# A change to a kernel

A Trainium2 kernel in Tile. Each change is traced through the code before it is run; then its result is given, and at the end why.

## The inputs

From the reference program:

~~~python
D_MODEL = 2048
BATCH = 1
SEQ = 256
DEPTH = 2
N_A_LAYERS = max(DEPTH // 2, 1)
N_B_LAYERS = DEPTH - N_A_LAYERS
SSM_EXPAND = 2
D_INNER = SSM_EXPAND * D_MODEL
SSM_HEAD_DIM = 64
SSM_HEADS = D_INNER // SSM_HEAD_DIM
SSM_GROUPS = 8
D_STATE = 128
D_CONV = 4
CHUNK = 128
GN = SSM_GROUPS * D_STATE
CONV_DIM = D_INNER + 2 * GN
D_IN_PROJ = D_INNER + CONV_DIM + SSM_HEADS
ATT_HEAD_DIM = 64
ATT_HEADS = D_MODEL // ATT_HEAD_DIM
KV_HEADS = 4
Q_PER_KV = ATT_HEADS // KV_HEADS
Q_WIDTH = ATT_HEADS * ATT_HEAD_DIM
KV_WIDTH = KV_HEADS * ATT_HEAD_DIM
WINDOW = 128
ROT_DIM = ATT_HEAD_DIM // 4
ROPE_THETA = 500000.0
ALPHA = (2.0 * DEPTH) ** 0.25
BETA = (8.0 * DEPTH) ** -0.25
EPS = 1e-5
kernel_name = "yoco_mamba2_swa_sink_hybrid"
~~~

The reference program's inputs, by name, type and shape:

~~~text
x: float32 [1, 256, 2048]
positions: int32 [1, 256]
ln_g: float32 [2, 2048]
ln_b: float32 [2, 2048]
a_w_in: float32 [1, 2048, 10304]
a_conv_w: float32 [1, 4, 6144]
a_conv_b: float32 [1, 6144]
a_dt_bias: float32 [1, 64]
a_log: float32 [1, 64]
a_d: float32 [1, 64]
a_norm_w: float32 [1, 4096]
a_w_out: float32 [1, 4096, 2048]
kv_w: float32 [2048, 512]
kv_b: float32 [512]
b_w_in: float32 [1, 2048, 4096]
b_q_bias: float32 [1, 2048]
b_sinks: float32 [1, 32]
b_w_out: float32 [1, 2048, 2048]
~~~

## The kernel

This version passes the check below.

~~~python
import math
from contextlib import ExitStack
import concourse.bass as bass
import concourse.tile as tile
from concourse import mybir
from concourse._compat import with_exitstack
F32 = mybir.dt.float32
F32R = mybir.dt.float32r
I32 = mybir.dt.int32
AF = mybir.ActivationFunctionType
ALU = mybir.AluOpType
AX = mybir.AxisListType
P = 128
S = 256
D = 2048
KT = D // P
NG = 8
DI = 4096
KT2 = DI // P
NHD = 64
EPS = 1e-5
NR, NH, NL = 5, 4, 4
AHEAD = 2
TD, TS, CB0, TR0, Y0, CB1 = 5, 5, 8, 9, 10, 5
NORM_AT = 11
NFIRST = 2
FIRST = [(0, 2), (2, 4), (4, 6), (6, 9), (9, 12), (12, 16)]
ZPRI = 200
PRE = 1
CPRI = 0
OUT_AT = [[], [6, 7, 8, 9]] + [[3, 5, 7, 9]] * 5 + [[7]]
BLOCKS = list(range(10))
BLOCKS0 = [6, 7, 8, 9, 0, 1, 2, 3, 4, 5]
CB_AT, TR_AT, NSM = 3, 4, 7
B_ORDER = [("q", 0), ("g", 0), ("q", 1), ("g", 1), ("o", 0), ("q", 2), ("g", 2), ("o", 1),
           ("q", 3), ("g", 3), ("o", 2), ("o", 3)]
ALPHA = (2.0 * 2) ** 0.25
NEG = -1.0e30
TWO_PI = 2.0 * math.pi
CW1 = 6.28125
CW2 = 0.00193500518798828125
CW3 = TWO_PI - CW1 - CW2
ROUND = 12582912.0
QUANT = 1536.0
PC_CONV = 0
PC_D = PC_CONV + 48 * 5
PC_NW = PC_D + 32
PC_DTB = PC_NW + 32
PC_ALOG = PC_DTB + 1
PC_END = PC_ALOG + 1
@with_exitstack
def trunk(ctx: ExitStack, tc: tile.TileContext, A: dict, out: bass.AP, dbg=None):
    nc = tc.nc
    PSUM = bass.MemoryType.PSUM
    def pool(name, bufs=1, side=None, space=None, stack=ctx):
        kw = {"space": space} if space is not None else {}
        return stack.enter_context(
            tc.tile_pool(name=name, bufs=bufs, side=side, reuse_waits="tile", **kw)
        )
    cst = pool("cst")
    wp = pool("wp")
    mm_ps = pool("mm_ps", space=PSUM)
    ax_ps = pool("ax_ps", space=PSUM)
    dram = pool("dram", space=bass.MemoryType.DRAM)
    uid = [0]
    def nm(s):
        uid[0] += 1
        return f"{s}_{uid[0]}"
    def mm_tile():
        return mm_ps.tile([P, 512], F32, tag="mm", name=nm("mm"), bufs=4)
    def ax_tile():
        return ax_ps.tile([P, 512], F32, tag="ax", name=nm("ax"), bufs=4)
    cc = cst.tile([P, 896], F32, tag="cc", name="cc")
    ident = cc[:, 0:128]
    ones = cc[:, 128:256]
    mask_ssd = cc[:, 256:640]
    mask_a1 = cc[:, 640:896]
    mask_a0 = cc[:, 768:896]
    pc = cst.tile([P, PC_END], F32, tag="pc", name="pc")
    eps_t = cst.tile([P, 1], F32, tag="eps", name="eps_t")
    nc.gpsimd.memset(eps_t[:], EPS)
    class Unit:
        __slots__ = ("h", "l")
    def split_tiles(at):
        return [
            wp.tile([P, 2112], F32R, tag=tag, name=nm(tag), bufs=n)[:, at : at + 2048]
            for tag, n in (("wh", NH), ("wl", NL))
        ]
    def load_unit(src, at=0):
        u = Unit()
        hi, lo = split_tiles(at)
        raws = []
        for c in range(2):
            raw = wp.tile([P, 1024], F32, tag="wr", name=nm("wr"), bufs=NR)
            nc.sync.dma_start(raw[:], src[:, c * 1024 : (c + 1) * 1024])
            raws.append(raw)
        for c in range(2):
            sl = slice(c * 1024, (c + 1) * 1024)
            nc.scalar.activation(hi[:, sl], raws[c][:], AF.Copy)
            nc.vector.tensor_tensor(lo[:, sl], raws[c][:], hi[:, sl].bitcast(F32), ALU.subtract)
        u.h = hi
        u.l = lo
        return u
    def load_first(ss):
        us = [Unit() for _ in ss]
        for u in us:
            u.h, u.l = split_tiles(0)
        xraws = [
            ap.tile([P, 6, S], F32, tag="e", name=nm("xraw"), bufs=2),
            ap.tile([P, 6, S], F32, tag="e", name=nm("xraw"), bufs=2),
            ap.tile([P, 4, S], F32, tag="yz", name=nm("xraw"), bufs=1),
        ]
        for k0, k1 in FIRST:
            n = k1 - k0
            sl = slice(k0 * P, k1 * P)
            xraw = xraws[k0 // 6][:, k0 % 6 : k0 % 6 + n, :]
            for i, u in enumerate(us):
                raw = wp.tile([P, 1024], F32, tag="wr", name=nm("wr"), bufs=NR)[:, : n * P]
                nc.sync.dma_start(raw, ss[i][:, sl])
                if i == 0:
                    nc.sync.dma_start(xraw, A["xt"][:, k0:k1, :])
                nc.scalar.activation(u.h[:, sl], raw, AF.Copy)
                nc.vector.tensor_tensor(u.l[:, sl], raw, u.h[:, sl].bitcast(F32), ALU.subtract)
                if i == 0:
                    nc.scalar.activation(xH(k0, k1), xraw, AF.Copy)
                    nc.vector.tensor_tensor(xL(k0, k1), xraw, xH(k0, k1).bitcast(F32), ALU.subtract)
        return us
    srcs = [A["wdt"]]
    def wo_srcs(name, j):
        return [A[name][j * 4 + i] for i in range(4)]
    for g in range(NG):
        for b in range(10):
            srcs.append(A["wa"][g * 10 + b])
            if g > 0 and b in OUT_AT[g]:
                srcs.append(A["wo"][(g - 1) * 4 + OUT_AT[g].index(b)])
        if g > 0:
            srcs += [A["wo"][(g - 1) * 4 + i] for i in range(len(OUT_AT[g]), 4)]
    srcs += wo_srcs("wo", NG - 1) + [A["wkv"][i] for i in range(4)]
    shifted = set()
    for what, j in B_ORDER:
        if what == "g":
            shifted.update(range(len(srcs), len(srcs) + 4))
        srcs += wo_srcs({"q": "wq", "g": "wg", "o": "wb"}[what], j)
    units = []
    used = [0]
    def next_unit():
        if not units:
            units.extend(load_first(srcs[:NFIRST]))
            nc.sync.dma_start(pc[:], A["pc"])
        while len(units) < min(used[0] + 1 + AHEAD, len(srcs)):
            if len(units) == 5:
                nc.sync.dma_start(cc[:], A["cc"])
            if len(units) in (8, 9):
                i = len(units) - 8
                nc.sync.dma_start(xr[:, i, :], A["xk"][:, i, :])
                nc.scalar.activation(xr[:, i, :], xr[:, i, :], AF.Copy, scale=ALPHA)
            units.append(load_unit(srcs[len(units)], 16 if len(units) in shifted else 0))
        used[0] += 1
        return units[used[0] - 1]
    def mac(ps, ah, al, bh, bl, first, last):
        nc.tensor.matmul(ps, ah, bh, start=first, stop=False)
        nc.tensor.matmul(ps, ah, bl, start=False, stop=False)
        nc.tensor.matmul(ps, al, bh, start=False, stop=last)
    pending = []
    def later(n, fn):
        pending.append([n, fn])
    def tick():
        ready = []
        for it in list(pending):
            it[0] -= 1
            if it[0] <= 0:
                pending.remove(it)
                ready.append(it[1])
        for fn in ready:
            fn()
    def drain():
        while pending:
            tick()
    xp = pool("xp", side="right")
    xr = xp.tile([P, 2 * D + 120], F32, tag="xr", name="xr")[:, : 2 * D].rearrange("p (h d) -> p h d", h=2)
    a_stack = ExitStack()
    yp = pool("yp", stack=a_stack)
    w_stack = ExitStack()
    ap = pool("ap", stack=w_stack)
    class Split:
        def __init__(self, name, first, at0, at1):
            gap = (at1 - at0) % 256 // 4
            t = ap.tile([P, KT * S + 128], F32R, tag=name, name=name)
            a = at0 // 4
            b = a + first * S + gap
            self.first = first
            self.parts = [
                t[:, a : a + first * S].rearrange("p (k s) -> p k s", s=S),
                t[:, b : b + (KT - first) * S].rearrange("p (k s) -> p k s", s=S),
            ]
        def __call__(self, k0, k1):
            i = int(k0 >= self.first)
            assert i or k1 <= self.first
            o = self.first * i
            return self.parts[i][:, k0 - o : k1 - o, :]
    xH = Split("xH", 2, 0, 192)
    xL = Split("xL", 2, 64, 192)
    def out_unit(aH, aL, h, u, nb, first, rms=None):
        ps = mm_tile()
        hs = slice(h * P, (h + 1) * P)
        for k in range(4):
            ks = slice(k * 512, (k + 1) * 512)
            nc.tensor.matmul(ps[:], aH[:, k, hs], u.h[:, ks], start=k == 0, stop=False)
            nc.tensor.matmul(ps[:], aL[:, k, hs], u.h[:, ks], start=False, stop=False)
            nc.tensor.matmul(ps[:], aH[:, k, hs], u.l[:, ks], start=False, stop=k == 3)
        v = xr[:, h, nb * 512 : (nb + 1) * 512]
        if first:
            nc.vector.scalar_tensor_tensor(v, v, ALPHA, ps[:], ALU.mult, ALU.add)
        elif rms is not None:
            nc.vector.scalar_tensor_tensor(v, ps[:], rms[:, h : h + 1], v, ALU.mult, ALU.add)
        else:
            nc.vector.tensor_tensor(v, v, ps[:], ALU.add)
    def out_last(aH, aL, rms, stats, done):
        us = []
        for nb in range(4):
            us.append(next_unit())
            out_unit(aH, aL, 0, us[nb], nb, False, rms)
            stats(0, nb)
            if nb == 0:
                out_unit(aH, aL, 1, us[nb], nb, False, rms)
                stats(1, nb)
        done(0)
        for nb in range(1, 4):
            out_unit(aH, aL, 1, us[nb], nb, False, rms)
            stats(1, nb)
        done(1)
    def gemm_ws(us):
        pss = [mm_tile() for _ in us]
        for k0, k1 in FIRST:
            for ps, u in zip(pss, us):
                for k in range(k0, k1):
                    ks = slice(k * P, (k + 1) * P)
                    mac(
                        ps[:, :S], u.h[:, ks], u.l[:, ks], xH(k, k + 1)[:, 0, :], xL(k, k + 1)[:, 0, :],
                        k == 0, k == KT - 1,
                    )
        return pss
    dtx = ap.tile([P, 2, NHD], F32, tag="dtx", name="dtx")
    rtk = ap.tile([P, 2, 2 * NHD], F32, tag="rtk", name="rtk")
    rscr = dram.tile([P, S], F32, tag="rscr", name="rscr")
    def make_dt(ps):
        f = [ap.tile([P, S], F32, tag="sm", name=nm("f"), bufs=NSM) for _ in range(7)]
        u, e, rec, z, w, q, dt = [x[:] for x in f]
        nc.scalar.activation(u, ps[:, :S], AF.Identity, bias=pc[:, PC_DTB : PC_DTB + 1])
        nc.scalar.activation(e, u, AF.Abs)
        nc.scalar.activation(e, e, AF.Exp, scale=-1.0)
        aneg = ap.tile([P, 1], F32, tag="aneg", name="aneg")
        nc.scalar.activation(aneg[:], pc[:, PC_ALOG : PC_ALOG + 1], AF.Exp)
        nc.vector.tensor_scalar(aneg[:], aneg[:], -1.0, None, ALU.mult)
        nc.vector.tensor_scalar(rec, e, 2.0, None, ALU.add)
        nc.vector.reciprocal(rec, rec)
        nc.vector.tensor_tensor(z, e, rec, ALU.mult)
        nc.vector.tensor_tensor(w, z, z, ALU.mult)
        nc.vector.tensor_scalar(q, w, 1.0 / 15.0, None, ALU.mult)
        nc.vector.tensor_scalar(z, z, 2.0, None, ALU.mult)
        for d in (13.0, 11.0, 9.0, 7.0, 5.0, 3.0):
            nc.vector.scalar_tensor_tensor(q, q, 1.0 / d, w, ALU.add, ALU.mult)
        nc.vector.scalar_tensor_tensor(q, q, 1.0, z, ALU.add, ALU.mult)
        nc.vector.scalar_tensor_tensor(dt, u, 0.0, q, ALU.max, ALU.add)
        da, hi = e, rec
        nc.vector.tensor_scalar(da, dt, aneg[:], None, ALU.mult)
        nc.vector.tensor_scalar(hi, da, QUANT, None, ALU.add)
        nc.vector.tensor_scalar(hi, hi, QUANT, None, ALU.subtract)
        nc.vector.tensor_tensor(hi[64:128], da[64:128], hi[64:128], ALU.subtract)
        one = z
        nc.gpsimd.memset(one, 1.0)
        rc = w
        nc.vector.tensor_tensor_scan(rc, one, hi, 0.0, ALU.mult, ALU.add)
        nc.sync.dma_start(rscr[:], rc)
        return rc, dt, q
    def turn_dt(rc, dt, q):
        pt = ax_tile()
        for c in range(2):
            nc.tensor.transpose(pt[:, c * P : (c + 1) * P], rc[:, c * P : (c + 1) * P], ident)
            nc.tensor.transpose(
                pt[:, 256 + c * 64 : 320 + c * 64], dt[:64, c * P : (c + 1) * P], ident[:64, :64]
            )
        nc.scalar.copy(rtk[:], pt[:, :256].rearrange("p (c h) -> p c h", c=2))
        elo = q
        nc.scalar.activation(
            elo[:, :128].rearrange("p (c h) -> p c h", c=2), rtk[:, :, 64:128], AF.Exp, scale=-1.0
        )
        nc.vector.tensor_tensor(
            dtx[:], pt[:, 256:384].rearrange("p (c h) -> p c h", c=2),
            elo[:, :128].rearrange("p (c h) -> p c h", c=2), ALU.mult,
        )
    def conv_silu(ps, t, dst):
        def w(i):
            c = PC_CONV + t * 5 + i
            return pc[:, c : c + 1]
        a = ap.tile([P, S], F32, tag="cv", name=nm("cv"), bufs=3)
        with tc.high_priority(CPRI):
            nc.scalar.activation(a[:], ps[:, :S], AF.Identity, scale=w(3), bias=w(4))
            for sft in (1, 2, 3):
                nc.vector.scalar_tensor_tensor(
                    a[:, sft:], ps[:, : S - sft], w(3 - sft), a[:, sft:], ALU.mult, ALU.add
                )
        nc.scalar.activation(dst, a[:], AF.Tanh)
        nc.vector.scalar_tensor_tensor(dst, dst, 1.0, a[:], ALU.add, ALU.mult)
    rbs = {}
    es = {}
    def load_decay(g, hf):
        rb = ap.tile([P, 2, 4, S], F32, tag="rb", name=nm("rb"), bufs=1)
        h0 = g * 8 + hf * 4
        for part in range(2):
            nc.sync.dma_start(
                rb[:, part, :, :],
                rscr[part * 64 + h0 : part * 64 + h0 + 4, :]
                .rearrange("h q -> (h q)").partition_broadcast(P)
                .rearrange("p (h q) -> p h q", h=4),
            )
        rbs[g, hf] = rb
    def sum_decay(g, hf):
        rb = rbs[g, hf]
        h0 = g * 8 + hf * 4
        e = ap.tile([P, 4, 384], F32, tag="e", name=nm("e"), bufs=2)
        for h in range(4):
            nc.vector.scalar_tensor_tensor(
                e[:, h, :256], rb[:, 0, h, :], rtk[:, 0, h0 + h : h0 + h + 1], rb[:, 1, h, :],
                ALU.subtract, ALU.add,
            )
            nc.vector.scalar_tensor_tensor(
                e[:, h, 256:], rb[:, 0, h, 128:], rtk[:, 1, h0 + h : h0 + h + 1], rb[:, 1, h, 128:],
                ALU.subtract, ALU.add,
            )
        nc.vector.tensor_scalar(e[:], e[:], 80.0, None, ALU.min)
        es[g, hf] = e
    def exp_decay(g, hf):
        e = es[g, hf]
        nc.scalar.activation(e[:], e[:], AF.Exp)
    class G:
        pass
    gs = [G() for _ in range(NG)]
    def in_b(g, ps):
        gs[g].bt = ap.tile([P, S], F32, tag="bt", name=nm("bt"), bufs=1)
        conv_silu(ps, g * 6, gs[g].bt[:])
    def in_c(g, ps):
        gs[g].ct = ap.tile([P, S], F32, tag="ct", name=nm("ct"), bufs=1)
        conv_silu(ps, g * 6 + 1, gs[g].ct[:])
    def in_xs(g, i, ps):
        xs = ap.tile([P, S], F32, tag="sm", name=nm("xs"), bufs=NSM)
        conv_silu(ps, g * 6 + 2 + i, xs[:])
        gs[g].__dict__.setdefault("xs", {})[i] = xs
    def in_z(g, i, ps):
        z = ap.tile([P, S], F32, tag="zz", name=nm("z"), bufs=4)
        with tc.high_priority(ZPRI):
            nc.scalar.activation(z[:], ps[:, :S], AF.Tanh, scale=0.5)
            nc.vector.scalar_tensor_tensor(z[:], z[:], 1.0, ps[:, :S], ALU.add, ALU.mult)
        gs[g].__dict__.setdefault("z", {})[i] = z
    def cb(g):
        st = gs[g]
        cbm = ap.tile([P, 384], F32, tag="cbm", name=nm("cbm"), bufs=1)
        ps = ax_tile()
        nc.tensor.matmul(ps[:, :256], st.bt[:, :128], st.ct[:], start=True, stop=True)
        nc.tensor.matmul(ps[:, 256:384], st.bt[:, 128:], st.ct[:, 128:], start=True, stop=True)
        nc.vector.tensor_tensor(cbm[:], ps[:, :384], mask_ssd, ALU.mult)
        for hf in range(2):
            e = es[g, hf]
            nc.vector.tensor_tensor(
                e[:], e[:], cbm[:].unsqueeze(1).to_broadcast([P, 4, 384]), ALU.mult
            )
    def tr(g, i):
        st = gs[g]
        ps = ax_tile()
        for c in range(2):
            nc.tensor.transpose(
                ps[:, c * P : (c + 1) * P], st.xs[i][:, c * P : (c + 1) * P], ident
            )
        xd = ap.tile([P, 2, 2, 64], F32, tag="xd", name=nm("xd"), bufs=4)
        hh = g * 8 + 2 * i
        nc.vector.tensor_tensor(
            xd[:], ps[:, :256].rearrange("p (c h d) -> p c h d", c=2, h=2),
            dtx[:, :, hh : hh + 2].unsqueeze(3).to_broadcast([P, 2, 2, 64]), ALU.mult,
        )
        st.__dict__.setdefault("xd", {})[i] = xd
    def ymm(g, i):
        st = gs[g]
        if i == 0:
            st.yz = ap.tile([P, 4, S], F32, tag="yz", name=nm("yz"), bufs=1)
        ps = ax_tile()
        xd = st.xd[i]
        for c in range(2):
            cols = slice(c * 128, 256)
            for r in range(2):
                e = es[g, i // 2][:, 2 * (i % 2) + r, :]
                nc.tensor.matmul(
                    ps[64 * r : 64 * r + 64, cols], xd[:, c, r, :], e[:, 256:] if c else e[:, :256],
                    start=c == 0, stop=c == 1,
                )
        col = PC_D + g * 4 + i
        nc.vector.scalar_tensor_tensor(
            st.yz[:, i, :], st.xs[i][:], pc[:, col : col + 1], ps[:, :256], ALU.mult, ALU.add
        )
    def gate(g, i):
        st = gs[g]
        v = st.yz[:, i, :]
        nc.gpsimd.tensor_tensor(v, v, st.z[i][:], ALU.mult)
        q = ap.tile([P, S], F32, tag="sm", name=nm("sq"), bufs=NSM)
        nc.gpsimd.tensor_tensor(q[:], v, v, ALU.mult)
        if i == 0:
            st.ss = q
        else:
            nc.gpsimd.tensor_tensor(st.ss[:], st.ss[:], q[:], ALU.add)
        if i == 0:
            st.y = (
                yp.tile([P, 4, S], F32R, tag="yH", name=nm("yH"), bufs=2),
                yp.tile([P, 4, S], F32R, tag="yL", name=nm("yL"), bufs=2),
            )
        yH, yL = st.y
        c = PC_NW + g * 4 + i
        nc.scalar.activation(yH[:, i, :], v, AF.Copy, scale=pc[:, c : c + 1])
        nc.vector.scalar_tensor_tensor(
            yL[:, i, :], v, pc[:, c : c + 1], yH[:, i, :].bitcast(F32), ALU.mult, ALU.subtract
        )
    def norm(g):
        st = gs[g]
        ps = ax_tile()
        for h in range(2):
            nc.tensor.matmul(
                ps[:, h : h + 1], st.ss[:, h * P : (h + 1) * P], ones[:, 0:1], start=True, stop=True
            )
        r = yp.tile([P, 32], F32, tag="rms", name=nm("r"), bufs=2)[:, :2]
        nc.scalar.activation(r, ps[:, :2], AF.Ln, scale=1.0 / 2048.0, bias=eps_t[:])
        nc.scalar.activation(r, r, AF.Exp, scale=-0.5)
        st.rms = r
    def group(g):
        for b in range(10):
            if g == 0 and b < NFIRST - 1:
                ps = first_ps[b + 1]
            else:
                ps = gemm_ws([next_unit()])[0]
            k = BLOCKS0[b] if g == 0 else BLOCKS[b]
            if k >= 6:
                in_z(g, k - 6, ps)
            elif k >= 2:
                in_xs(g, k - 2, ps)
            else:
                (in_b, in_c)[k](g, ps)
            for fn, *a in plan.pop(10 * g + b, ()):
                fn(*a)
            if b in OUT_AT[g]:
                out_units(g - 1, [OUT_AT[g].index(b)])
        if g == NG - 1:
            out_units(g - 1, [1])
            last = [it for t in sorted(plan) for it in plan[t]]
            for fn, *a in last[:-1]:
                fn(*a)
            out_units(g - 1, [2])
            fn, *a = last[-1]
            fn(*a)
            out_units(g - 1, [3])
        elif g > 0:
            out_units(g - 1, range(len(OUT_AT[g]), 4))
    def out_units(g, nbs):
        for nb in nbs:
            u = next_unit()
            for h in range(2):
                out_unit(*gs[g].y, h, u, nb, False, gs[g].rms)
    first_ps = gemm_ws([next_unit() for _ in range(NFIRST)])
    for c0, c1 in ((PC_CONV, PC_CONV + 240), (PC_NW, PC_NW + 32)):
        nc.vector.tensor_scalar(pc[:, c0:c1], pc[:, c0:c1], 0.5, None, ALU.mult)
    with tc.high_priority():
        dts = make_dt(first_ps[0])
        load_decay(0, 0)
    cs = cst.tile([P, 2, 8], F32, tag="cs", name="cs")
    sn = cst.tile([P, 2, 8], F32, tag="sn", name="sn")
    def rotary():
        posi = ap.tile([P, 2], I32, tag="posi", name="posi")
        tc.keep_in_program_order(nc.gpsimd.dma_start(posi[:], A["pos"]))
        inv = ap.tile([P, 8], F32, tag="inv", name="inv")
        tc.keep_in_program_order(nc.gpsimd.dma_start(inv[:], A["inv"]))
        posf = ap.tile([P, 2], F32, tag="posf", name="posf")
        nc.vector.tensor_copy(posf[:], posi[:])
        ang = ap.tile([P, 2, 8], F32, tag="ang", name="ang")
        nn = ap.tile([P, 2, 8], F32, tag="nn", name="nn")
        for h in range(2):
            nc.vector.tensor_scalar(ang[:, h, :], inv[:], posf[:, h : h + 1], None, ALU.mult)
        nc.vector.tensor_scalar(nn[:], ang[:], 1.0 / TWO_PI, None, ALU.mult)
        nc.vector.tensor_scalar(nn[:], nn[:], ROUND, None, ALU.add)
        nc.vector.tensor_scalar(nn[:], nn[:], ROUND, None, ALU.subtract)
        for c in (CW1, CW2, CW3):
            nc.vector.scalar_tensor_tensor(ang[:], nn[:], -c, ang[:], ALU.mult, ALU.add)
        nc.scalar.activation(sn[:], ang[:], AF.Sin)
        sh = ap.tile([P, 2, 8], F32, tag="sh", name="sh")
        nc.scalar.activation(sh[:], ang[:], AF.Sin, scale=0.5)
        nc.vector.tensor_tensor(sh[:], sh[:], sh[:], ALU.mult)
        nc.vector.tensor_scalar(cs[:], sh[:], -2.0, 1.0, ALU.mult, ALU.add)
    plan = {}
    def at(t, fn, *a):
        plan.setdefault(t, []).append((fn, *a))
    at(35, rotary)
    for g in range(NG):
        t = 10 * g
        n = 1 if g == 0 else 0
        if g == 0:
            at(TD, turn_dt, *dts)
            at(TS, sum_decay, 0, 0)
            at(TS, load_decay, 0, 1)
            at(TS + 1, sum_decay, 0, 1)
            at(TS + 1, exp_decay, 0, 0)
            at(TS + 1, exp_decay, 0, 1)
            pos = dict(cb=CB0, tr=TR0, z=0, norm=Y0 + 5)
        elif g == 1:
            at(Y0, load_decay, 1, 0)
            at(Y0 + 2, sum_decay, 1, 0)
            at(Y0 + 2, load_decay, 1, 1)
            at(Y0 + 4, sum_decay, 1, 1)
            at(Y0 + 5, exp_decay, 1, 0)
            at(Y0 + 5, exp_decay, 1, 1)
            pos = dict(z=6, cb=CB1, tr=5, norm=11)
        else:
            at(t - 5, load_decay, g, 0)
            at(t - 3, sum_decay, g, 0)
            at(t - 3, load_decay, g, 1)
            at(t - 1, sum_decay, g, 1)
            at(t, exp_decay, g, 0)
            at(t, exp_decay, g, 1)
            pos = dict(z=6, cb=CB_AT, tr=TR_AT, norm=NORM_AT)
        at(t + pos["cb"], cb, g)
        at(t + pos["tr"], tr, g, 0)
        at(t + pos["tr"], tr, g, 1)
        for k in range(2):
            for i in (2 * k, 2 * k + 1):
                at(t + pos["tr"] + 2 + 2 * k, ymm, g, i)
            if k == 0:
                at(t + pos["tr"] + 2, tr, g, 2)
                at(t + pos["tr"] + 2, tr, g, 3)
        for i in range(4):
            at(t + max(pos["tr"] + 2 + 2 * (i // 2), pos["z"] + i), gate, g, i)
        at(t + pos["norm"], norm, g)
    for g in range(NG):
        group(g)
    w_stack.close()
    x1_stack = ExitStack()
    x1s = pool("x1s", side="right", stack=x1_stack)
    x1H = x1s.tile([P, KT, S], F32R, tag="x1H", name="x1H")
    x1L = x1s.tile([P, KT, S], F32R, tag="x1L", name="x1L")
    def norm_stats(st, h, nb):
        nc.vector.bn_stats(st[:, h, nb, :], xr[:, h, nb * 512 : (nb + 1) * 512])
    def norm_scale(lp, st, h):
        mv = lp.tile([P, 2], F32, tag="mv", name=nm("mv"), bufs=2)
        nc.vector.bn_aggr(mv[:], st[:, h, :, :])
        rs = lp.tile([P, 1], F32, tag="rs", name=nm("rs"), bufs=2)
        nc.scalar.activation(rs[:], mv[:, 1:2], AF.Ln, bias=eps_t[:])
        nc.scalar.activation(rs[:], rs[:], AF.Exp, scale=-0.5)
        return mv, rs
    with ExitStack() as s2:
        lp = pool("lp", stack=s2)
        gb = lp.tile([P, 2, D], F32, tag="gb", name="gb1")
        nc.gpsimd.dma_start(gb[:, 0, :], A["lng"][0].partition_broadcast(P))
        nc.gpsimd.dma_start(gb[:, 1, :], A["lnb"][0].partition_broadcast(P))
        st1 = lp.tile([P, 2, 4, 6], F32, tag="st", name="st1")
        def done1(h):
            mv, rs = norm_scale(lp, st1, h)
            for c in range(4):
                sl = slice(c * 512, (c + 1) * 512)
                t = lp.tile([P, 512], F32, tag="t", name=nm("t"), bufs=2)
                nc.vector.scalar_tensor_tensor(
                    t[:], xr[:, h, sl], mv[:, 0:1], gb[:, 0, sl], ALU.subtract, ALU.mult
                )
                nc.vector.scalar_tensor_tensor(
                    xr[:, h, sl], t[:], rs[:], gb[:, 1, sl], ALU.mult, ALU.add
                )
                ps = ax_tile()
                for k in range(4):
                    nc.tensor.transpose(
                        ps[:, k * P : (k + 1) * P], xr[:, h, c * 512 + k * P : c * 512 + (k + 1) * P], ident
                    )
                dst = (slice(None), slice(c * 4, c * 4 + 4), slice(h * P, (h + 1) * P))
                psv = ps[:].rearrange("p (k t) -> p k t", k=4)
                nc.scalar.activation(x1H[dst], psv, AF.Copy)
                nc.vector.tensor_tensor(x1L[dst], psv, x1H[dst].bitcast(F32), ALU.subtract)
        if PRE:
            tc.keep_in_program_order(nc.scalar.preload_act_table_set("natural_log_exp_and_others"))
        out_last(*gs[NG - 1].y, gs[NG - 1].rms, lambda h, nb: norm_stats(st1, h, nb), done1)
    a_stack.close()
    bp = pool("bp")
    snk = bp.tile([P, 64], F32, tag="snk", name="snk")[:, :32]
    nc.gpsimd.dma_start(snk, A["snk"].partition_broadcast(P))
    def bias_row(src):
        t = bp.tile([P, 512], F32, tag="bias", name=nm("bias"), bufs=2)
        nc.gpsimd.dma_start(t[:], src.partition_broadcast(P))
        return t
    def rope(v, h, n):
        c = cs[:, h : h + 1, :].to_broadcast([P, n, 8])
        s = sn[:, h : h + 1, :].to_broadcast([P, n, 8])
        t = bp.tile([P, 4, 8, 8], F32, tag="rt", name=nm("rt"), bufs=1)
        x1, x2 = v[:, :, 0:8], v[:, :, 8:16]
        a, b, d, e = [t[:, i, :n, :] for i in range(4)]
        nc.vector.tensor_tensor(a, x1, c, ALU.mult)
        nc.vector.tensor_tensor(b, x2, s, ALU.mult)
        nc.vector.tensor_tensor(d, x2, c, ALU.mult)
        nc.vector.tensor_tensor(e, x1, s, ALU.mult)
        nc.vector.tensor_tensor(x1, a, b, ALU.subtract)
        nc.vector.tensor_tensor(x2, d, e, ALU.add)
    def x_stat(ps, h, u, ui):
        for k in range(4):
            kk = ui * 4 + k
            ks = slice(k * 512, (k + 1) * 512)
            hs = slice(h * P, (h + 1) * P)
            nc.tensor.matmul(ps[:], x1H[:, kk, hs], u.h[:, ks], start=kk == 0, stop=False)
            nc.tensor.matmul(ps[:], x1L[:, kk, hs], u.h[:, ks], start=False, stop=False)
            nc.tensor.matmul(ps[:], x1H[:, kk, hs], u.l[:, ks], start=False, stop=kk == KT - 1)
    kT = bp.tile([P, 4, S], F32, tag="kT", name="kT")
    vt = bp.tile([P, 2, S], F32, tag="vt", name="vt")
    kvb = bias_row(A["kvb"])
    kv_u = []
    for h in range(2):
        ps = mm_tile()
        for ui in range(4):
            if h == 0:
                kv_u.append(next_unit())
            x_stat(ps, h, kv_u[ui], ui)
        kd = bp.tile([P, 4, 2, 64], F32, tag="qt", name=nm("kd"), bufs=2)
        nc.vector.tensor_tensor(
            kd[:, :, 0, :], ps[:, :256].rearrange("p (j d) -> p j d", j=4),
            kvb[:, :256].rearrange("p (j d) -> p j d", j=4), ALU.add,
        )
        nc.vector.tensor_tensor(vt[:, h, :], ps[:, 256:], kvb[:, 256:], ALU.add)
        rope(kd[:, :, 0, :], h, 4)
        nc.gpsimd.tensor_copy(kd[:, :, 1, :], kd[:, :, 0, :])
        def ktr(h=h, kd=kd):
            pt = ax_tile()
            for j in range(4):
                nc.tensor.transpose(
                    pt[:, j * P : (j + 1) * P], kd[:, j, :, :].rearrange("p a d -> p (a d)"), ident
                )
            nc.scalar.copy(kT[:, :, h * P : (h + 1) * P], pt[:].rearrange("p (j t) -> p j t", j=4))
        later(2, ktr)
    qT = {}
    sg = {}
    os_ = {}
    def q_block(j):
        pss = [mm_tile(), mm_tile()]
        qb = bias_row(A["qb"][j * 512 : (j + 1) * 512])
        for ui in range(4):
            u = next_unit()
            for h in range(2):
                x_stat(pss[h], h, u, ui)
            tick()
        for h in range(2):
            qt = bp.tile([P, 8, 64], F32, tag="qt", name=nm("qt"), bufs=2)
            qf = qt[:].rearrange("p a d -> p (a d)")
            nc.vector.tensor_tensor(qf, pss[h][:], qb[:], ALU.add)
            rope(qt[:], h, 8)
            def qtr(h=h, qf=qf):
                pt = ax_tile()
                for p_ in range(4):
                    nc.tensor.transpose(
                        pt[:, p_ * P : (p_ + 1) * P], qf[:, p_ * P : (p_ + 1) * P], ident
                    )
                q2 = bp.tile([P, 4, P], F32, tag="qT", name=nm("qT"), bufs=2)
                nc.scalar.activation(
                    q2[:], pt[:].rearrange("p (a t) -> p a t", a=4), AF.Copy, scale=0.125
                )
                qT[j, h] = q2
            later(1, qtr)
    def gate_block(j):
        t = bp.tile([P, 4, S], F32, tag="sg", name=nm("sg"), bufs=2)
        sg[j] = t
        for p_ in range(4):
            u = next_unit()
            ps = mm_tile()
            for k in range(KT):
                ks = slice(k * P, (k + 1) * P)
                mac(ps[:, :S], u.h[:, ks], u.l[:, ks], x1H[:, k, :], x1L[:, k, :], k == 0, k == KT - 1)
            tick()
            nc.scalar.activation(t[:, p_, :], ps[:, :S], AF.Tanh, scale=0.5)
            nc.vector.scalar_tensor_tensor(
                t[:, p_, :], t[:, p_, :], 1.0, ps[:, :S], ALU.add, ALU.mult
            )
    def attend(j, h):
        nk = P * (h + 1)
        q2 = qT[j, h]
        p = bp.tile([P, 8, nk], F32, tag=f"p{h}", name=nm("p"), bufs=1)
        mask = mask_a1 if h else mask_a0
        per = 512 // nk
        for b in range(0, 4, per):
            pss = [ax_tile(), ax_tile()]
            for i in range(per):
                for par in range(2):
                    rows = slice(64 * par, 64 * par + 64)
                    nc.tensor.matmul(
                        pss[par][:, i * nk : (i + 1) * nk], q2[rows, b + i, :], kT[rows, j, :nk],
                        start=True, stop=True,
                    )
            for par in range(2):
                nc.vector.tensor_tensor(
                    p[:, par * 4 + b : par * 4 + b + per, :],
                    pss[par][:].rearrange("p (a k) -> p a k", a=per),
                    mask.unsqueeze(1).to_broadcast([P, per, nk]), ALU.add,
                )
        sk = snk[:, j * 8 : j * 8 + 8]
        sm = bp.tile([P, 8, 8], F32, tag="sm", name=nm("sm"), bufs=2)
        mx, ng, rs, es, ri = [sm[:, i, :] for i in range(5)]
        nc.vector.tensor_reduce(mx, p[:], AX.X, ALU.max)
        nc.vector.tensor_tensor(mx, mx, sk, ALU.max)
        nc.vector.tensor_scalar(ng, mx, -1.0, None, ALU.mult)
        nc.vector.tensor_tensor(es, sk, ng, ALU.add)
        nc.scalar.activation(es, es, AF.Exp)
        for r in range(8):
            nc.scalar.activation(
                p[:, r, :], p[:, r, :], AF.Exp, bias=ng[:, r : r + 1], accum_out=rs[:, r : r + 1]
            )
        nc.vector.tensor_tensor(rs, rs, es, ALU.add)
        nc.vector.reciprocal(ri, rs)
        nc.vector.tensor_tensor(p[:], p[:], ri.unsqueeze(2).to_broadcast([P, 8, nk]), ALU.mult)
        pts = {}
        def turn_p():
            for kc in range(h + 1):
                for par in range(2):
                    pt = ax_tile()
                    for a in range(4):
                        nc.tensor.transpose(
                            pt[:, a * P : (a + 1) * P], p[:, par * 4 + a, kc * P : (kc + 1) * P], ident
                        )
                    t = bp.tile([P, 512], F32, tag="pt", name=nm("pt"), bufs=4)
                    if par:
                        nc.scalar.copy(t[:], pt[:])
                    else:
                        nc.vector.tensor_copy(t[:], pt[:])
                    pts[kc, par] = t
        def pv():
            ov = ax_tile()
            for kc in range(h + 1):
                for par in range(2):
                    nc.tensor.matmul(
                        ov[64 * par : 64 * par + 64, :], vt[:, kc, j * 64 : j * 64 + 64], pts[kc, par][:],
                        start=kc == 0, stop=kc == h,
                    )
            o = bp.tile([P, 4, P], F32, tag="o", name=nm("o"), bufs=1)
            hs = slice(h * P, (h + 1) * P)
            nc.vector.scalar_tensor_tensor(
                o[:], ov[:].rearrange("p (a t) -> p a t", a=4), 0.5, sg[j][:, :, hs], ALU.mult, ALU.mult
            )
            if j not in os_:
                os_[j] = (
                    bp.tile([P, 4, S], F32R, tag="oH", name=nm("oH"), bufs=2),
                    bp.tile([P, 4, S], F32R, tag="oL", name=nm("oL"), bufs=2),
                )
            oH, oL = os_[j]
            nc.scalar.activation(oH[:, :, hs], o[:], AF.Copy)
            nc.vector.tensor_tensor(oL[:, :, hs], o[:], oH[:, :, hs].bitcast(F32), ALU.subtract)
        last = j == 3
        later(3 if last else 3 + h, turn_p)
        later(4 if last else 4 + h, pv)
    for what, j in B_ORDER[:-1]:
        if what == "q":
            q_block(j)
            for h in range(2):
                later(2 + h, lambda j=j, h=h: attend(j, h))
        elif what == "g":
            gate_block(j)
        else:
            for nb in range(4):
                u = next_unit()
                for h in range(2):
                    out_unit(*os_[j], h, u, nb, j == 0)
                tick()
    drain()
    x1_stack.close()
    gp = pool("gp", side="right")
    gb2 = [gp.tile([P, D], F32, tag=f"gb{i}", name=f"gb2_{i}") for i in range(2)]
    nc.gpsimd.dma_start(gb2[0][:], A["lng"][1].partition_broadcast(P))
    nc.gpsimd.dma_start(gb2[1][:], A["lnb"][1].partition_broadcast(P))
    st2 = bp.tile([P, 2, 4, 6], F32, tag="st", name="st2")
    def done2(h):
        mv, rs = norm_scale(bp, st2, h)
        if h:
            dg = bp.tile([P, P], F32, tag="dg", name="dg")
            pss = [ax_tile(), ax_tile()]
            for c in range(2):
                sl = slice(c * 512, (c + 1) * 512)
                nc.tensor.matmul(pss[c][:], ones[0:1, :], gb2[1][0:1, sl], start=True, stop=False)
            nc.scalar.activation(dg[:], ident, AF.Copy, scale=rs[:])
            for c in range(4):
                sl = slice(c * 512, (c + 1) * 512)
                v = xr[:, h, sl]
                o = out[h * P : (h + 1) * P, sl]
                t = bp.tile([P, 512], F32, tag="pt", name=nm("t"), bufs=4)
                nc.vector.scalar_tensor_tensor(
                    t[:], v, mv[:, 0:1], gb2[0][:, sl], ALU.subtract, ALU.mult
                )
                if c < 2:
                    nc.tensor.matmul(pss[c][:], dg[:], t[:], start=False, stop=True)
                    nc.scalar.copy(v, pss[c][:])
                    nc.scalar.dma_start(o, v)
                else:
                    nc.vector.scalar_tensor_tensor(v, t[:], rs[:], gb2[1][:, sl], ALU.mult, ALU.add)
                    nc.sync.dma_start(o, v)
            return
        for c in range(4):
            sl = slice(c * 512, (c + 1) * 512)
            v = xr[:, h, sl]
            t = bp.tile([P, 512], F32, tag="pt", name=nm("t"), bufs=4)
            nc.vector.scalar_tensor_tensor(
                t[:], v, mv[:, 0:1], gb2[0][:, sl], ALU.subtract, ALU.mult
            )
            nc.scalar.activation(t[:], t[:], AF.Copy, scale=rs[:])
            nc.gpsimd.tensor_tensor(v, t[:], gb2[1][:, sl], ALU.add)
            nc.sync.dma_start(out[h * P : (h + 1) * P, sl], v)
    if PRE:
        tc.keep_in_program_order(nc.scalar.preload_act_table_set("natural_log_exp_and_others"))
    out_last(*os_[3], None, lambda h, nb: norm_stats(st2, h, nb), done2)
def _layout(inputs):
    import numpy as np
    f = {k: np.asarray(v) for k, v in inputs.items()}
    c = np.ascontiguousarray
    a = {}
    x = f["x"][0]
    a["xt"] = c(x.T.reshape(KT, P, S).transpose(1, 0, 2))
    a["xk"] = c(x.reshape(2, P, D).transpose(1, 0, 2))
    def wstat(w):
        k, n = w.shape
        return c(w.reshape(k // P, P, n // P, P).transpose(2, 1, 0, 3).reshape(n // P, P, k))
    def xstat(w, per, n):
        k, m = w.shape
        return c(
            w.reshape(k // (per * P), per, P, m // n, n).transpose(3, 0, 2, 1, 4).reshape(-1, P, per * n)
        )
    w = f["a_w_in"][0]
    o_xs, o_b, o_c, o_dt = DI, 2 * DI, 2 * DI + 1024, 2 * DI + 2048
    order = []
    for g in range(NG):
        blk = [o_b + g * P, o_c + g * P]
        blk += [o_xs + g * 512 + i * P for i in range(4)]
        blk += [g * 512 + i * P for i in range(4)]
        order += [blk[k] for k in (BLOCKS0 if g == 0 else BLOCKS)]
    cols = np.concatenate([np.arange(s, s + P) for s in order])
    a["wa"] = wstat(w[:, cols])
    a["wdt"] = wstat(np.concatenate([w[:, o_dt:], w[:, o_dt:]], 1))[0]
    conv = np.concatenate([f["a_conv_w"][0], f["a_conv_b"]], 0)
    corder = []
    for g in range(NG):
        corder += [o_b - DI + g * P, o_c - DI + g * P] + [g * 512 + i * P for i in range(4)]
    cv = np.stack([conv[:, s : s + P] for s in corder], 0).transpose(2, 0, 1).reshape(P, 240)
    dsk = np.repeat(f["a_d"][0], 64).reshape(32, P).T
    nw = f["a_norm_w"][0].reshape(32, P).T
    two = lambda v: np.concatenate([v, v])[:, None]
    a["pc"] = c(np.concatenate([cv, dsk, nw, two(f["a_dt_bias"][0]), two(f["a_log"][0])], 1))
    wo = f["a_w_out"][0]
    a["wo"] = xstat(wo, 4, 512).reshape(4, NG, P, 2048).transpose(1, 0, 2, 3).reshape(32, P, 2048)
    a["lng"], a["lnb"] = f["ln_g"], f["ln_b"]
    a["wkv"] = xstat(f["kv_w"], 4, 512)
    a["kvb"] = f["kv_b"]
    wi = f["b_w_in"][0]
    a["wq"] = xstat(wi[:, :D], 4, 512)
    a["wg"] = wstat(wi[:, D:])
    a["qb"] = f["b_q_bias"][0]
    a["snk"] = f["b_sinks"][0].reshape(4, 4, 2).transpose(0, 2, 1).reshape(32)
    wb = f["b_w_out"][0]
    a["wb"] = xstat(wb, 4, 512).reshape(4, 4, P, 2048).transpose(1, 0, 2, 3).reshape(16, P, 2048)
    a["pos"] = c(f["positions"][0].reshape(2, P).T)
    inv = (np.float64(500000.0) ** (-np.arange(0, 16, 2) / 16.0)).astype(np.float32)
    a["inv"] = np.tile(inv[None], (P, 1))
    i = np.arange(P)
    cc = np.zeros((P, 896), np.float32)
    cc[:, 0:128] = np.eye(P)
    cc[:, 128:256] = 1.0
    tri = (i[None, :] >= i[:, None]).astype(np.float32)
    cc[:, 256:384] = tri
    cc[:, 384:512] = 1.0
    cc[:, 512:640] = tri
    cc[:, 640:768] = np.where(i[None, :] > i[:, None], 0.0, NEG)
    cc[:, 768:896] = np.where(i[None, :] <= i[:, None], 0.0, NEG)
    a["cc"] = cc
    return {k: c(v) for k, v in a.items()}
def kernel(**inputs):
    import concourse.bacc as _bacc
    import concourse.tile as _tile
    from concourse import mybir as _mybir
    from concourse.bass_utils import run_bass_kernel_spmd as _run
    nc = _bacc.Bacc("TRN2", target_bir_lowering=False, num_devices=1)
    arrays, args = {}, {}
    for name, a in _layout(inputs).items():
        arrays[f"in_{name}"] = a
        args[name] = nc.dram_tensor(
            f"in_{name}", a.shape, _mybir.dt.from_np(a.dtype), kind="ExternalInput"
        ).ap()
    out = nc.dram_tensor("out_0", (S, D), _mybir.dt.float32, kind="ExternalOutput").ap()
    with _tile.TileContext(nc) as tc:
        trunk(tc, args, out)
    r = _run(nc, [arrays], core_ids=[0])
    return r.results[0]["out_0"].reshape(1, S, D)
~~~

## The check

Each version is built for the chip and then run in the instruction-level simulator with its race detector on. The run must end, and the outputs must be finite and agree with the reference within bounds. A version can fail by a data race, a semaphore race, a deadlock, NaN or inf, wrong values, a read of memory that it has not written, or a refusal by the build. The simulator fills memory that was never written with NaN and refuses most reads of bytes that still belong to an earlier tile. Tile gives a tile its slot at its first write; tiles of one tag take their slots in the order in which the code first writes them, while other ready work may be reordered; a deadlock over slots is found when the kernel is built.

## Change 1, to the kernel above

~~~diff
--- before.py
+++ after.py
@@ -36,6 +36,7 @@
            ("q", 3), ("g", 3), ("o", 2), ("o", 3)]
 ALPHA = (2.0 * 2) ** 0.25
 NEG = -1.0e30
+BIG = math.exp(80.0)
 TWO_PI = 2.0 * math.pi
 CW1 = 6.28125
 CW2 = 0.00193500518798828125
@@ -185,7 +186,7 @@
     class Split:
         def __init__(self, name, first, at0, at1):
             gap = (at1 - at0) % 256 // 4
-            t = ap.tile([P, KT * S + 128], F32R, tag=name, name=name)
+            t = ap.tile([P, KT * S + 64], F32R, tag=name, name=name)
             a = at0 // 4
             b = a + first * S + gap
             self.first = first
@@ -271,7 +272,9 @@
         nc.gpsimd.memset(one, 1.0)
         rc = w
         nc.vector.tensor_tensor_scan(rc, one, hi, 0.0, ALU.mult, ALU.add)
-        nc.sync.dma_start(rscr[:], rc)
+        nc.sync.dma_start(rscr[0:64, :], rc[:64])
+        nc.scalar.activation(hi[64:128], rc[64:128], AF.Exp)
+        nc.sync.dma_start(rscr[64:128, :], hi[64:128])
         return rc, dt, q
     def turn_dt(rc, dt, q):
         pt = ax_tile()
@@ -280,10 +283,10 @@
             nc.tensor.transpose(
                 pt[:, 256 + c * 64 : 320 + c * 64], dt[:64, c * P : (c + 1) * P], ident[:64, :64]
             )
-        nc.scalar.copy(rtk[:], pt[:, :256].rearrange("p (c h) -> p c h", c=2))
+        nc.scalar.activation(rtk[:], pt[:, :256].rearrange("p (c h) -> p c h", c=2), AF.Copy, scale=-1.0)
         elo = q
         nc.scalar.activation(
-            elo[:, :128].rearrange("p (c h) -> p c h", c=2), rtk[:, :, 64:128], AF.Exp, scale=-1.0
+            elo[:, :128].rearrange("p (c h) -> p c h", c=2), rtk[:, :, 64:128], AF.Exp
         )
         nc.vector.tensor_tensor(
             dtx[:], pt[:, 256:384].rearrange("p (c h) -> p c h", c=2),
@@ -304,35 +307,33 @@
         nc.vector.scalar_tensor_tensor(dst, dst, 1.0, a[:], ALU.add, ALU.mult)
     rbs = {}
     es = {}
+    els = {}
     def load_decay(g, hf):
-        rb = ap.tile([P, 2, 4, S], F32, tag="rb", name=nm("rb"), bufs=1)
+        rb = ap.tile([P, 4, S], F32, tag="rb", name=nm("rb"), bufs=2)
         h0 = g * 8 + hf * 4
-        for part in range(2):
-            nc.sync.dma_start(
-                rb[:, part, :, :],
-                rscr[part * 64 + h0 : part * 64 + h0 + 4, :]
-                .rearrange("h q -> (h q)").partition_broadcast(P)
-                .rearrange("p (h q) -> p h q", h=4),
-            )
+        nc.sync.dma_start(
+            rb[:],
+            rscr[h0 : h0 + 4, :]
+            .rearrange("h q -> (h q)").partition_broadcast(P)
+            .rearrange("p (h q) -> p h q", h=4),
+        )
         rbs[g, hf] = rb
-    def sum_decay(g, hf):
+    def load_low(g):
+        el = ap.tile([P, 4, S], F32, tag="el", name=nm("el"), bufs=1)
+        rows = rscr[64 + g * 8 : 64 + g * 8 + 8, :].rearrange("(i r) q -> r i q", r=2)
+        for r in range(2):
+            nc.sync.dma_start(el[64 * r : 64 * r + 64, :, :], rows[r].partition_broadcast(64))
+        els[g] = el
+    def decay(g, hf):
         rb = rbs[g, hf]
         h0 = g * 8 + hf * 4
         e = ap.tile([P, 4, 384], F32, tag="e", name=nm("e"), bufs=2)
         for h in range(4):
-            nc.vector.scalar_tensor_tensor(
-                e[:, h, :256], rb[:, 0, h, :], rtk[:, 0, h0 + h : h0 + h + 1], rb[:, 1, h, :],
-                ALU.subtract, ALU.add,
-            )
-            nc.vector.scalar_tensor_tensor(
-                e[:, h, 256:], rb[:, 0, h, 128:], rtk[:, 1, h0 + h : h0 + h + 1], rb[:, 1, h, 128:],
-                ALU.subtract, ALU.add,
-            )
-        nc.vector.tensor_scalar(e[:], e[:], 80.0, None, ALU.min)
+            for c, cols in ((0, slice(0, 256)), (1, slice(256, 384))):
+                nc.scalar.activation(
+                    e[:, h, cols], rb[:, h, c * P :], AF.Exp, bias=rtk[:, c, h0 + h : h0 + h + 1]
+                )
         es[g, hf] = e
-    def exp_decay(g, hf):
-        e = es[g, hf]
-        nc.scalar.activation(e[:], e[:], AF.Exp)
     class G:
         pass
     gs = [G() for _ in range(NG)]
@@ -361,8 +362,8 @@
         nc.vector.tensor_tensor(cbm[:], ps[:, :384], mask_ssd, ALU.mult)
         for hf in range(2):
             e = es[g, hf]
-            nc.vector.tensor_tensor(
-                e[:], e[:], cbm[:].unsqueeze(1).to_broadcast([P, 4, 384]), ALU.mult
+            nc.vector.scalar_tensor_tensor(
+                e[:], e[:], BIG, cbm[:].unsqueeze(1).to_broadcast([P, 4, 384]), ALU.min, ALU.mult
             )
     def tr(g, i):
         st = gs[g]
@@ -393,9 +394,9 @@
                     start=c == 0, stop=c == 1,
                 )
         col = PC_D + g * 4 + i
-        nc.vector.scalar_tensor_tensor(
-            st.yz[:, i, :], st.xs[i][:], pc[:, col : col + 1], ps[:, :256], ALU.mult, ALU.add
-        )
+        v = st.yz[:, i, :]
+        nc.vector.tensor_tensor(v, ps[:, :256], els[g][:, i, :], ALU.mult)
+        nc.vector.scalar_tensor_tensor(v, st.xs[i][:], pc[:, col : col + 1], v, ALU.mult, ALU.add)
     def gate(g, i):
         st = gs[g]
         v = st.yz[:, i, :]
@@ -496,30 +497,26 @@
     at(35, rotary)
     for g in range(NG):
         t = 10 * g
-        n = 1 if g == 0 else 0
         if g == 0:
             at(TD, turn_dt, *dts)
-            at(TS, sum_decay, 0, 0)
             at(TS, load_decay, 0, 1)
-            at(TS + 1, sum_decay, 0, 1)
-            at(TS + 1, exp_decay, 0, 0)
-            at(TS + 1, exp_decay, 0, 1)
+            at(TS, load_low, 0)
+            at(TS, decay, 0, 0)
+            at(TS + 1, decay, 0, 1)
             pos = dict(cb=CB0, tr=TR0, z=0, norm=Y0 + 5)
         elif g == 1:
             at(Y0, load_decay, 1, 0)
-            at(Y0 + 2, sum_decay, 1, 0)
-            at(Y0 + 2, load_decay, 1, 1)
-            at(Y0 + 4, sum_decay, 1, 1)
-            at(Y0 + 5, exp_decay, 1, 0)
-            at(Y0 + 5, exp_decay, 1, 1)
+            at(Y0, load_decay, 1, 1)
+            at(Y0 + 2, decay, 1, 0)
+            at(Y0 + 4, load_low, 1)
+            at(Y0 + 4, decay, 1, 1)
             pos = dict(z=6, cb=CB1, tr=5, norm=11)
         else:
             at(t - 5, load_decay, g, 0)
-            at(t - 3, sum_decay, g, 0)
-            at(t - 3, load_decay, g, 1)
-            at(t - 1, sum_decay, g, 1)
-            at(t, exp_decay, g, 0)
-            at(t, exp_decay, g, 1)
+            at(t - 4, load_decay, g, 1)
+            at(t - 3, decay, g, 0)
+            at(t - 1, decay, g, 1)
+            at(t, load_low, g)
             pos = dict(z=6, cb=CB_AT, tr=TR_AT, norm=NORM_AT)
         at(t + pos["cb"], cb, g)
         at(t + pos["tr"], tr, g, 0)
~~~

### Trace

1. Hunks in order.
- `BIG = exp(80)`: an fp32 immediate, about 5.5e34.
- `Split`: the xH and xL tiles shrink from 4224 to 4160 elements per partition.
- `make_dt`: `rscr` is written by two DMAs; rows 64..127 now hold exp of `rc[64:128]`, staged in `hi[64:128]`.
- `turn_dt`: `rtk` is negated on copy; `elo` drops `scale=-1.0`.
- `load_decay`: tag `rb` goes from [P,2,4,S] bufs 1 to [P,4,S] bufs 2. New `load_low`, tag `el`, [P,4,S], bufs 1. `decay` replaces `sum_decay` and `exp_decay` with ScalarE Exp and a pointer bias; the VectorE clamp at 80 is removed.
- `cb`: min with BIG, then multiply by `cbm`.
- `ymm`: `v = ps * el`, then `xs*D + v`.
- Plan: new times for the loads and `decay`.

2. Do the `Split` views fit in 4160 elements? xH: a=0, gap=192//4=48, b=560, end 560+14·256=4144. xL: a=16, gap=128//4=32, b=16+512+32=560, end 4144. Both are 16 elements inside.

3. SBUF growth: `rb` stays at 8192 B (2×4096), `el` adds 4096 B, the Splits give back 512 B, net +3584 B per partition. Does the A phase fit? In bytes:
- cst: cc 3584, pc 1224→1248, eps 32, cs 64, sn 64 = 4992.
- wp: 8×8448 + 5×4096 = 88064.
- xp: 4216×4 = 16864.
- yp: 4×4096 + 256 = 16640.
- ap: xH and xL 33280, e 12288, yz 4096, dtx 512, rtk 1024, sm 7168, cv 3072, rb 8192, el 4096, bt and ct 2048, zz 4096, cbm 1536, xd 4096, aneg 32, rotary tiles 288 = 85824.

The total is 212384 B. The Trainium skill, "SBUF — State Buffer", gives 224 KiB less 16 KiB scratch, about 208 KiB, which leaves about 400 B. Without the Split trim the total is 212896 B. The exact padding and any further reservation are not printed, so the margin is thin but positive.

4. `make_dt`: `hi[64:128]` is last read by the scan, then rewritten by ScalarE from `rc[64:128]`, both starting at partition 64. Tile tracks that write-after-read and the DMA's read. `hi` is an `sm` slot, released after the DMA; the `xs` tiles that need it wait on that DMA, which depends on nothing later. The two DMAs cover rows 0..63 and 64..127 of `rscr`, so every row read is written. The low part per step is at most 2^-14 (ulp of 1536 is 2^-13), so its sum over 256 steps is under 0.016 and exp is near 1.

5. Algebra. The old form was e = exp(Rhi[q] − Rhi[s] + Rlo[q]), with exp(−Rlo[s]) folded into `dtx`. Now `rtk` = −R, so `elo = exp(rtk[:, :, 64:128])` is still exp(−Rlo[s]). `decay` gives exp(rb + bias) = exp(Rhi[q] − Rhi[s]). For c=0 the input is `rb[:, h, 0:]`, 256 columns into `e[:, h, 0:256]`; for c=1 it is `rb[:, h, 128:]`, 128 columns into 256:384. Shapes agree. The factor exp(Rlo[q]) depends only on head and q, so it can be applied after the matmul.

6. `el` layout. `ymm(g,i)` puts head `4*(i//2) + 2*(i%2) + r` = 2i+r on partitions 64r..64r+63. `"(i r) q -> r i q"` with r=2 picks row 64+g·8+2i+r, written to `el[64r:64r+64, i, :]`. For g=7, rows 120..127, in range. `v = ps * el` has one PSUM input and one SBUF input, both from partition 0. The D skip term is added after the scaling, as required. All 256 columns of `ps` are written by c=0.

7. Slots, g=0 and g=1. `rb(0,0)` is loaded before the loop and `rb(0,1)` at step 5 in the second slot. `decay(0,0)` at 5 follows `turn_dt` at 5 in list order, so `rtk` exists. The `e` slots are freed from `xraw` early. g=0's `ymm` runs at 11 and 13. At 10 both `rb` loads for g=1 wait on `decay(0,·)`, already emitted. `decay(1,0)` at 12 needs `e(0,0)`, last read at 11. At 14, `load_low(1)` needs `el(0)`, last read at 13, and `decay(1,1)` needs `e(0,1)`, last read at 13.

8. Slots, later groups. g=1: cb 15, ymm 17 and 19. g=2: loads at 15 and 16; `decay(2,0)` at 17 comes after g=1's entries in `plan[17]`, so after `ymm(1,0..1)`; `decay(2,1)` at 19 after `ymm(1,2..3)`; `load_low(2)` at 20. For g=3..7, ymm(g−1) runs at t−4 and t−2, decay at t−3 and t−1, `load_low` at t, cb at t+3. For g=7: 65, 66, 67, 69, 70, and ymm at 76 and 78. Every slot's readers precede the next first write, so no cycle forms.

9. The removed clamp. `tensor_scalar(e, e, 80.0, min)` stood before Exp; now Exp sees the raw difference. For s > q, which is masked only later, the argument Rhi[q] − Rhi[s] is positive, equal to the sum of dt·|A| over steps q+1..s, up to 127 steps within a block. fp32 exp overflows above about 88.7, which needs a mean dt·|A| of 0.70 per step. The input draw is not printed. The old clamp at 80 indicates that such arguments are expected: with |A| up to about 16, dt near 0.05 reaches it, and `x·W` in `u` raises the mean of softplus. Among 64 heads an overflow is likely.

10. What follows the overflow? `decay` writes +inf into `e`. In `cb`, min(inf, BIG) = 5.5e34, times `cbm` = 0 at masked places, gives 0, not NaN. Unmasked entries have arguments ≤ 0 up to rounding. So the output is finite and right if inf may stand in SBUF between `decay` and `cb`. The check counts NaN or inf that turns up on the way, and the tile `e` holds inf as an instruction output of `decay` and as the input of `cb`. Whether the simulator stops on it, the Trainium skill does not say; the old code never produced it, since exp(80) is finite.

11. Legality of `cb`: two SBUF tensor inputs from partition 0, an fp32 immediate, and a [P,4,384] broadcast with two free dims. The bias `rtk[:, c, h0+h : h0+h+1]` is a [P,1] fp32 pointer. The `el` DMA names each destination element once, with contiguous 1 KiB rows.

12. Weighing. Bounds, layout, algebra and slot order close. Space fits by about 400 B, leaving a small chance of refusal at build. The open fault is step 9: the first `decay` call on a fast-decaying head writes inf on every schedule if the cumulative decay exceeds 88.7, which the former clamp suggests. The later min would repair the values, so a pass is possible if intermediates go unchecked. The forecast is a failure by inf on the way.

Verdict before the run: it produces NaN or inf (chance of passing: 42 in 100).

### Result

The version produced NaN or inf.

~~~text
NonfiniteError: dt.float32@rb_327_2566_set+768:[[1024, 128], [1, 256]]_acted has 1905 nonfinite elements, 5.8135986328125%
~~~

## Trying a fix

Step 9 found it. Element offset 768 of `rb`'s 1024 per partition, 256 columns wide, is `decay`'s `c=0` input at `h=3`; 1905 of 32768 Exp results overflow there. `BIG` in `cb` comes too late, so the bound must precede Exp; VectorE can add and clamp together.

~~~diff
--- before.py
+++ after.py
@@ -331,7 +331,8 @@
         for h in range(4):
             for c, cols in ((0, slice(0, 256)), (1, slice(256, 384))):
-                nc.scalar.activation(
-                    e[:, h, cols], rb[:, h, c * P :], AF.Exp, bias=rtk[:, c, h0 + h : h0 + h + 1]
-                )
+                nc.vector.tensor_scalar(
+                    e[:, h, cols], rb[:, h, c * P :], rtk[:, c, h0 + h : h0 + h + 1], 80.0, ALU.add, ALU.min
+                )
+        nc.scalar.activation(e[:], e[:], AF.Exp)
         es[g, hf] = e
     class G:
~~~

Every Exp argument is now at most 80, so no result exceeds about 5.5e34, and `cbm` zeroes the masked places. Unmasked arguments stay at or below zero, so the bound leaves them alone. No tile is added; `e` and `rb` keep their slots and program order. The pointer and immediate scalars fit one instruction. What remains is a fault hidden behind the stop, in `load_low` or in the late scaling of `ymm`; both traced clean. Chance of passing: 88 in 100.

The patched version passed the check.

The run confirms the bound before Exp and meets no second fault, though it was not run on a chip. The patch removes the overflow that the message reports. It gives up part of the change: `decay` again spends eight VectorE adds per call in place of the ScalarE bias. The low part stays out of `e`. With arguments held at 80, the min with `BIG` in `cb` is left nearly idle and could go.

## Why change 1 failed

The deciding rule comes from the message: a nonfinite activation result stops the run, whatever follows. In the original kernel `tensor_scalar(e[:], e[:], 80.0, None, ALU.min)` ran before Exp; the change moved the clamp behind it.

On a chip likely only the checker objects: `ALU.min` with `BIG` precedes the multiply by 0, so an inf would be clamped (not run).

The trace in hindsight. Steps 9 and 10 decided it. Both leaned on guesses, step 9 on the unprinted input draw and step 10 on whether the simulator stops at an intermediate inf; the result settles both. The run also settles step 3: the build accepted the space.

The `nm` counter in `rb_327`, counted through the code, is that of `load_decay(3, 1)`, so the run stopped at `decay(3, 1)`; `load_decay(0, 0)` gets `rb_37`. The sums recount: 85824 B for `ap`, 212384 B in total, about 400 B of margin. The patched version adds no tile to them.

To carry over. When a change moves a clamp from before an Exp to after it, bound the Exp argument over every entry, those that are masked only later included; the simulator stops on a nonfinite activation result even where a following min and mask would remove it.
